# A change to a kernel

A Trainium2 kernel in raw Bass. Each change is traced through the code before it is run; then its result is given, and at the end why.

## The inputs

From the reference program:

~~~python
D_MODEL = 1024
BATCH = 1
SEQ = 256
DEPTH = 2
N_A = DEPTH // 2
N_B = DEPTH - N_A
D_FF = 2816
LRU_WIDTH = D_MODEL
LRU_BLOCKS = 4
LRU_BW = LRU_WIDTH // LRU_BLOCKS
CONV_W = 4
LRU_C = 8.0
N_HEADS = 16
HEAD_DIM = 64
D_ATTN = N_HEADS * HEAD_DIM
Q_BLOCK = 128
EPS = 1e-6
GRID_W = 64
CTX_LEN = 256
FOUR_GROUPS = 4
FOUR_GC = D_MODEL // 8
FOUR_WIDTH = FOUR_GROUPS * FOUR_GC
NA_HEADS = 8
NA_HEAD_DIM = D_MODEL // 16
NA_WIDTH = NA_HEADS * NA_HEAD_DIM
NA_WIN_ROWS = 8
NA_WIN_COLS = 16
POOL_SIZES = (2, 4, 8, 16)
POOL_GC = D_MODEL // len(POOL_SIZES)
MLP_HIDDEN = 4 * D_MODEL
N_MOD = 6
RMS_EPS = 1e-6
N_EVEN = (DEPTH + 1) // 2
N_ODD = DEPTH // 2
_drawn_inputs = setup_inputs
def setup_inputs(seed=0):
    out = dict(first_inputs(seed))
    for name, value in second_inputs(seed + 1).items():
        if name != "x":
            out[name + "_2"] = value
    return out
def setup_inputs(seed=0):
    import zlib
    import numpy as np
    out = dict(_drawn_inputs(seed))
    spreads = {}
    factors = {'ffn1_norm': 8.0,
     'mix_norm': 4.568,
     'a_b_r': 8.0,
     'a_b_i': 8.0,
     'kv_norm': 5.112,
     'k_norm': 8.0,
     'q_norm': 8.0,
     'ffn2_norm': 8.0,
     'norm1_g_2': 7.466,
     'norm2_g_2': 14.7,
     'q_norm_g_2': 24.853,
     'k_norm_g_2': 8.0,
     'rpb_2': 64.0,
     'pool_scale_2': 28.168}
    for name, (base, spread) in spreads.items():
        noise = np.random.default_rng([zlib.crc32(name.encode()), seed]).standard_normal(out[name].shape)
        drawn = base * np.exp(spread * noise) if base else spread * noise
        out[name] = __import__('jax').numpy.asarray(drawn.astype(out[name].dtype))
    for name, factor in factors.items():
        out[name] = (out[name] * factor).astype(out[name].dtype)
    return out
~~~

## The kernel

This version passes the check below. Parts that the changes do not touch are left out, as marked.

~~~python
from contextlib import ExitStack
import numpy as np
from concourse import bass, mybir
F32 = mybir.dt.float32
F32R = mybir.dt.float32r
ALU = mybir.AluOpType
ACT = mybir.ActivationFunctionType
AX_X = mybir.AxisListType.X
P = 128
D = 1024
T = 256
NC = D // P
# ... lines 13 to 16 left out
CONV = 4
HD = 64
EPS = 1e-6
# ... lines 20 to 23 left out
AHEAD = 6
FFU = 4 * FFS + 2
MODG = 6
PHASES = [("ffn0", FFU), ("rec", 8), ("gate", 8), ("r", 2), ("i", 2), ("wout", 8), ("ffn1", FFU),
          ("k", 8), ("v", 8), ("ffn2", FFU), ("q", 8), ("wo", 8), ("ffn3", FFU),
          ("fq2", 8), ("k2", 4), ("v2", 4), ("four", 2), ("woe", 8), ("mlp0", 4 * MLS),
          ("pool", 2), ("mlp1", 4 * MLS)]
AT = {}
_n = 0
for _name, _count in PHASES:
    AT[_name] = _n
# ... lines 35 to 37 left out
SMALL = ["ffn1_0", "ffn1_1", "mix_0", "mix_1", "kv", "ffn2_0", "ffn2_1", "n1_0", "n1_1", "n2_0", "n2_1",
# ... lines 39 to 52 left out
OPS = {n: i for i, n in enumerate("ffn0 mix0 y ffn1 kv ffn2 mix1 att ffn3 even mixed mlp0 pooled mlp1".split())}
ACC = {n: i for i, n in enumerate("ffn0 rec gate r i wout ffn1 k v ffn2 q wo ffn3 fq2 k2 v2 woe mlp0 pool mlp1".split())}
RD = {n: i for i, n in enumerate("ffn0 rec gate wout ffn1 k v ffn2 q wo ffn3 fq2 k2 v2 woe mlp0 pool mlp1".split())}
NORMS = "start ffn0 wout ffn1 ctx ffn2 wo ffn3 woe mlp0 pool".split()
NRM = {n: i for i, n in enumerate(NORMS)}
# ... lines 58 to 60 left out
STEPS = {"ffn0": 0, "ffn1": FFS, "ffn2": 2 * FFS, "ffn3": 3 * FFS, "mlp0": 4 * FFS, "mlp1": 4 * FFS + MLS}
class Signals:
    def __init__(self, sem):
# ... lines 64 to 82 left out
        self.ms_ready = sem("ms_ready")
        self.root_ready = sem("root_ready")
# ... lines 85 to 156 left out
def build(nc, stream, x_in, ctx_in, small, consts, late, cnt, tab, out):
    with ExitStack() as es:
# ... lines 159 to 176 left out
        buf5 = sb("buf5", NC * (T + CONV - 1))
        psum = es.enter_context(nc.psum_tensor("psum", [P, 8, 512], F32))
# ... lines 179 to 188 left out
        pad = buf5[:, :].rearrange("p (k t) -> p k t", k=NC)
        t2, sil, h32 = buf5[:, 0:512], buf5[:, 512:768], buf5[:, 768:1280]
        mod_rows = buf5[0:4, 1280:1792]
        ms, root_t = nrm[:, 0:512], nrm[:, 512:1024]
        head_rs = buf5[:, 1536:2048]
# ... lines 194 to 213 left out
        S = Signals(sem)
# ... lines 215 to 235 left out
        def _(pool):
            gp = nc.gpsimd
            def sum_squares(n):
                for b in range(1, 4):
# ... lines 240 to 243 left out
                    gp.tensor_tensor(a, a, buf[4][:, half(b)], ALU.add).then_inc(S.pool_sum, 1)
                pool.wait_ge(S.pool_sum, 3 * n + 3)
                gp.tensor_tensor(buf[4][:, 0:T], buf[4][:, 0:T], buf[4][:, T:2 * T], ALU.add).then_inc(S.ssq_ready, 1)
            pool.wait_ge(S.hi_ready, 4)
            pool.dma_start(cst[:, CC["tri"]:], consts[:, CC["tri"]:]).then_inc(S.mixer_consts_in, 16)
            for n, name in enumerate(NORMS):
                if name == "ctx":
                    pool.dma_start(buf[3][:, :], ctx_in).then_inc(S.ctx_in, 16)
                if name == "woe":
                    pool.wait_ge(S.acc_ready, 4 * ACC["ffn3"] + 4)
                    pool.dma_start(buf5[:, 0:NLATE], late).then_inc(S.late_in, 16)
# ... lines 255 to 262 left out
        def _(act):
            sc = nc.scalar
            nxt = [0]
            def split_hi(c, i=0):
# ... lines 267 to 271 left out
                sc.activation(w_hi[:, u], raw[:, u], ACT.Copy).then_inc(S.hi_ready, 1)
            def pump_to(last):
                while nxt[0] <= min(last, UNITS - 1):
                    split_hi(nxt[0])
                    nxt[0] += 1
# ... lines 277 to 282 left out
            def square(n, src, b):
                if b == 0 and n:
                    act.wait_ge(S.ms_psum, n)
                sc.activation(buf[4][:, half(b)], src[:, half(b)], ACT.Square).then_inc(S.sq_ready, 1)
            def root(n):
                act.wait_ge(S.ms_ready, n + 1)
                sc.activation(root_t[:, 0:T], ms[:, 0:T], ACT.Sqrt).then_inc(S.root_ready, 1)
            def gain_operand(gain, name, norm=True, early=0):
                for b in range(4):
                    x_updated(name, b)
                    for k in (2 * b, 2 * b + 1):
                        sc.activation(u_hi[:, k, 0:T], x[:, k, :], ACT.Identity, scale=col(gain, k))\
                          .then_inc(S.operand_hi, 1)
                    if norm:
                        square(NRM[name], x_t, b)
                pump_to(early - 1)
                if norm:
                    root(NRM[name])
            def norm_only(name):
                for b in range(4):
                    x_updated(name, b)
                    square(NRM[name], x_t, b)
                root(NRM[name])
            def buffer_operand(src, ready, base=0):
                for b in range(4):
                    act.wait_ge(ready, base + b + 1)
                    sc.activation(u_hi[:, 2 * b:2 * b + 2, 0:T], ck(src)[:, 2 * b:2 * b + 2, :], ACT.Copy)\
                      .then_inc(S.operand_hi, 2)
            def swiglu(name):
                c0, h0, g0 = AT[name], STEPS[name], MODG * int(name[3])
                def copy_rows(g):
                    act.wait_ge(S.mod_rows, g + 1)
                    if not isinstance(g, int) or g:
                        act.wait_ge(S.mod_turned, g)
                    sc.activation(mod_rows, psum[0:4, 6, :], ACT.Copy).then_inc(S.mod_copied, 1)
                def hidden(j, par, c, i=0, n_units=4, rows=None):
                    act.wait_ge(S.up_scaled, h0 + j + 1)
                    sc.activation(sil, t2[:, 0:T], ACT.Silu).then_inc(S.gated, 1)
                    for n in range(min(n_units, 2)):
                        split_hi(c + n, i)
                    act.wait_ge(S.hid_f32, h0 + j + 1)
                    sc.activation(hid_hi[:, par, 0:T], h32[:, 0:T], ACT.Copy).then_inc(S.hid_hi_ready, 1)
                    if rows is not None:
                        copy_rows(rows)
                    for n in range(2, n_units):
                        split_hi(c + n, i)
                pump_to(c0 + AHEAD + 4)
                with act.Fori(0, (FFS - 2) // 4) as i:
                    for s in range(4):
                        hidden(4 * i + s, s % 2, c0 + 5 + 4 * s + AHEAD, 2 * i, rows=g0 + i if s == 1 else None)
                hidden(FFS - 2, 0, c0 + FFU - 5 + AHEAD)
                hidden(FFS - 1, 1, None, n_units=0, rows=g0 + MODG - 1)
                split_hi(c0 + FFU - 1 + AHEAD)
                nxt[0] = c0 + FFU + AHEAD
            def sqrelu(name):
                c0, h0 = AT[name], STEPS[name]
                assert nxt[0] == c0 + AHEAD
                def hidden(j, par):
                    act.wait_ge(S.hid_f32, h0 + j + 1)
                    sc.activation(hid_hi[:, par, :], h32, ACT.Copy).then_inc(S.hid_hi_ready, 1)
                pump_to(c0 + 1 + AHEAD)
                with act.Fori(0, (MLS - 2) // 2) as i:
                    for s in range(2):
                        c = c0 + 2 + 4 * s + AHEAD
# ... lines 347 to 351 left out
                nxt[0] = c0 + 4 * MLS - 6 + AHEAD
                pump_to(c0 + 4 * MLS - 5 + AHEAD)
                hidden(MLS - 2, 0)
                pump_to(c0 + 4 * MLS - 3 + AHEAD)
                hidden(MLS - 1, 1)
                pump_to(c0 + 4 * MLS - 1 + AHEAD)
            def head_norm(name, t, pieces, w):
                for b in range(pieces):
                    act.wait_ge(S.acc_read, 4 * RD["fq2" if name == "q2" else name] + b + 1 + (2 if name == "q2" else 0))
                    sc.activation(buf[4][:, half(b)], t[:, half(b)], ACT.Square).then_inc(S.head_sq, 1)
            def head_root(name, w):
                act.wait_ge(S.head_ms, HN[name] + 1)
                sc.activation(root_t[0:16, 0:w], ms[0:16, 0:w], ACT.Sqrt).then_inc(S.head_root, 1)
            act.wait_ge(S.params_in, 16)
            sc.activation(ty("cond", n=16), col("cond", n=16), ACT.Silu).then_inc(S.cond_silu, 1)
            act.wait_ge(S.cond_silu, 1)
            sc.activation(cond[:, :, 0:2], ty("cond", n=16).rearrange("p (k c) -> p k c", c=2), ACT.Copy).then_inc(S.cond_hi_ready, 1)
            act.wait_ge(S.lam_abs, 1)
            sc.activation(ty("e", n=NC), ty("negabs", n=NC), ACT.Exp).then_inc(S.lam_exp, 1)
            pump_to(1)
            for b in range(4):
                x_updated("start", b)
                for k in (2 * b, 2 * b + 1):
                    sc.activation(u_hi[:, k, 0:T], x[:, k, :], ACT.Identity, scale=col("ffn1_0", k))\
# ... lines 376 to 379 left out
            pump_to(AHEAD + 1)
            root(0)
            swiglu("ffn0")
            gain_operand("mix_0", "ffn0")
            pump_to(AT["rec"] + 7 + 3)
            xc = ck(buf[0])
            for b in range(4):
                act.wait_ge(S.acc_read, 4 * RD["rec"] + b + 1)
                for k in (2 * b, 2 * b + 1):
                    sc.activation(xc[:, k, :], pad[:, k, 0:T], ACT.Identity, bias=col("cb", k), scale=col("cw0", k))\
                      .then_inc(S.conv_first, 1)
            pump_to(AT["gate"] + 7)
            for b in range(4):
                act.wait_ge(S.conv_tap, NC * (CONV - 2) + 2 * b + 2)
                sc.activation(u_hi[:, 2 * b:2 * b + 2, T:2 * T], xc[:, 2 * b:2 * b + 2, :], ACT.Copy)\
                  .then_inc(S.xc_hi, 1)
            pump_to(AT["i"] + 1)
            for b in range(4):
                act.wait_ge(S.acc_read, 4 * RD["gate"] + b + 1)
                sc.activation(buf[1][:, half(b)], buf[1][:, half(b)], ACT.Gelu_apprx_tanh).then_inc(S.gelu_done, 1)
            r, ig, tn = ck(buf[2]), ck(buf[3]), ck(buf[4])
            for g, (dst, bias, name) in enumerate(((r, "br", "r"), (ig, "bi", "i"))):
                for k in range(NC):
                    act.wait_ge(S.acc_ready, 4 * ACC[name] + k // 2 + 1)
                    sc.activation(dst[:, k, :], bank2(4 * g + k // 2)[:, k % 2, :], ACT.Sigmoid, bias=col(bias, k))\
                      .then_inc(S.gates_read, 1)
            pump_to(AT["wout"] + 3)
            act.wait_ge(S.lam_ready, 2)
            act.wait_ge(S.ms_psum, NRM["ffn0"] + 1)
            act.wait_ge(S.gates_read, NC)
            for k in range(NC):
                sc.activation(tn[:, k, :], r[:, k, :], ACT.Tanh, scale=ty("sp8", k)).then_inc(S.lru_tanh, 1)
            act.wait_ge(S.lru_tanh, NC)
            for k in range(NC):
                sc.activation(r[:, k, :], r[:, k, :], ACT.Exp, scale=ty("nsp8", k)).then_inc(S.lru_decay, 1)
            for b in range(4):
                act.wait_ge(S.lru_m2, b + 1)
                sc.activation(buf[4][:, half(b)], buf[4][:, half(b)], ACT.Sqrt).then_inc(S.lru_sqrt, 1)
            buffer_operand(buf[1], S.lru_y)
            pump_to(AT["ffn1"] + AHEAD - 1)
            gain_operand("ffn2_0", "wout", early=AT["ffn1"] + AHEAD + 4)
            swiglu("ffn1")
            gain_operand("kv", "ffn1")
            pump_to(AT["v"] + 4)
            act.wait_ge(S.ms_psum, NRM["ffn1"] + 1)
            head_norm("k", buf[1], 4, T)
            head_root("k", T)
            pump_to(AT["ffn2"] + AHEAD - 1)
            act.wait_ge(S.acc_ready, 4 * ACC["v"] + 4)
            gain_operand("ffn1_1", "ffn1", norm=False)
            act.wait_ge(S.ctx_in, 16)
# ... lines 431 to 443 stand in the diff
            head_root("q", T)
            pump_to(AT["wo"] + 4)
            zs = [buf[3], buf[4]]
            sp_t = buf5
            n_att = 4 * STICK
            def decay_terms(g):
                act.wait_ge(S.z_masked, g + 1)
                if g:
                    act.wait_ge(S.cum_ready, g)
                sc.activation(sp_t[:, 0:n_att], zs[g % 2][:, 0:n_att], ACT.Abs).then_inc(S.z_abs, 1)
                act.wait_ge(S.z_abs, g + 1)
                sc.activation(sp_t[:, 0:n_att], sp_t[:, 0:n_att], ACT.Exp, scale=-1.0).then_inc(S.e_ready, 1)
                act.wait_ge(S.e_ready, g + 1)
                sc.activation(sp_t[:, 0:n_att], sp_t[:, 0:n_att], ACT.Ln, bias=1.0).then_inc(S.l_ready, 1)
            sc.preload_act_table_set("natural_log_exp_and_others")
            decay_terms(0)
            for g in range(4):
                if g < 3:
                    decay_terms(g + 1)
                act.wait_ge(S.w_arg, g + 1)
                sc.activation(zs[g % 2][:, 0:n_att], zs[g % 2][:, 0:n_att], ACT.Exp).then_inc(S.w_ready, 1)
                act.wait_ge(S.o_ready, g + 1)
                sc.activation(u_hi[:, 2 * g:2 * g + 2, 0:T], bank2(4), ACT.Copy).then_inc(S.operand_hi, 2)
            pump_to(AT["ffn3"] + AHEAD - 1)
            gain_operand("ffn2_1", "wo", early=AT["ffn3"] + AHEAD + 4)
            swiglu("ffn3")
            norm_only("ffn3")
            pump_to(AT["fq2"] + 3)
            buffer_operand(buf[3], S.full_ready, 0)
            pump_to(AT["k2"] + 2)
            act.wait_ge(S.ms_psum, NRM["ffn3"] + 1)
            head_norm("q2", buf[0][:, 1024:2048], 2, T)
            pump_to(AT["v2"] + 3)
            head_root("q2", T)
            act.wait_ge(S.head_sum, HN["q2"] + 1)
            head_norm("k2", buf[1], 4, 512)
            head_root("k2", 512)
            pump_to(AT["four"] + 1)
            for g in range(4):
                act.wait_ge(S.dft1, g + 1)
                if g >= 2:
                    act.wait_ge(S.dft2, g - 1)
                elif g == 0:
                    act.wait_ge(S.head_sum, HN["k2"] + 1)
                sc.activation(buf[4][:, 1024 + (g % 2) * 512:1536 + (g % 2) * 512], psum[:, 4 + g % 2, :], ACT.Copy)\
# ... lines 489 to 492 left out
                sc.activation(hid_hi[:, g % 2, 0:T], psum[:, 6, 0:T], ACT.Copy).then_inc(S.mixed_hi, 1)
                act.wait_ge(S.dft3, g + 1)
                sc.activation(u_hi[:, g, 0:T], psum[:, 7, 0:T], ACT.Copy).then_inc(S.operand_hi, 1)
            pump_to(AT["woe"] + 4)
            pt = [buf[0][:, 0:1024], buf5[:, 1024:2048]]
            def na_exp(n):
                act.wait_ge(S.na_max, n + 1)
                e = buf5[:, (n % 2) * 512:(n % 2) * 512 + 512]
                sc.activation(e, e, ACT.Exp, bias=ty("na", 4 * (n % 2) + 1), accum_out=ty("na", 4 * (n % 2) + 2))\
                  .then_inc(S.na_e, 1)
            def na_turn(n):
# ... lines 504 to 508 left out
                sc.activation(dst, psum[:, 2 + qt, :].rearrange("p (k q) -> p k q", k=4), ACT.Copy)\
                  .then_inc(S.na_tout, 1)
            def na_hi(m):
                act.wait_ge(S.na_o, 2 * m + 2)
                sc.activation(u_hi[:, 4 + m, 0:T], psum[:, 4 + m % 2, 0:T], ACT.Copy).then_inc(S.operand_hi, 1)
# ... lines 514 to 521 left out
            pump_to(AT["mlp0"] + AHEAD - 1)
# ... lines 523 to 526 left out
            for g in range(4):
                act.wait_ge(S.pooled, g + 1)
                sc.activation(u_hi[:, 2 * g:2 * g + 2, 0:T],
                              buf[g][:, 1088:1600].rearrange("p (k t) -> p k t", k=2), ACT.Copy)\
                  .then_inc(S.operand_hi, 2)
            pump_to(AT["mlp1"] + AHEAD - 1)
# ... lines 533 to 539 left out
        def _(dve):
# ... lines 541 to 543 left out
            def link(ins):
                chain[0] += 1
                ins.then_inc(S.dve_chain, 1)
                dve.wait_ge(S.dve_chain, chain[0])
# ... lines 548 to 551 left out
            def pump_to(last):
                while nxt[0] <= min(last, UNITS - 1):
                    split_lo(nxt[0])
                    nxt[0] += 1
            def acc_ready(name, b):
                dve.wait_ge(S.acc_ready, 4 * ACC[name] + b + 1)
            def inverse_root(m, r, y):
                link(ve.reciprocal(y, r))
                link(ve.scalar_tensor_tensor(r, y, -0.5, m, ALU.mult, ALU.mult))
                link(ve.tensor_tensor(r, r, y, ALU.mult))
                return ve.scalar_tensor_tensor(y, r, 1.5, y, ALU.add, ALU.mult)
            def rms(name):
                n = NRM[name]
                dve.wait_ge(S.ms_psum, n + 1)
                ve.tensor_scalar(ms[:, 0:T], psum[:, 7, 0:T], 1.0 / D, EPS, ALU.mult, ALU.add).then_inc(S.ms_ready, 1)
                dve.wait_ge(S.root_ready, n + 1)
                link(inverse_root(ms[:, 0:T], root_t[:, 0:T], rstd[:, :]))
            def update_x(name, coef=None):
                for b in range(4):
                    acc_ready(name, b)
                    if coef is None or isinstance(coef, float):
                        ins = ve.scalar_tensor_tensor(x_t[:, half(b)], psum[:, b, :], coef or 1.0, x_t[:, half(b)],
                                                      ALU.mult, ALU.add)
                    else:
                        for k in (2 * b, 2 * b + 1):
                            ins = ve.scalar_tensor_tensor(x[:, k, :], bank2(b)[:, k % 2, :], coef(k), x[:, k, :],
                                                          ALU.mult, ALU.add)
# ... lines 579 to 584 left out
            def update_and_operand(name, op, gain, coef):
                for b in range(5):
                    if b < 4:
                        acc_ready(name, b)
                        ve.scalar_tensor_tensor(x_t[:, half(b)], psum[:, b, :], coef, x_t[:, half(b)],
                                                ALU.mult, ALU.add).then_inc(S.acc_read, 1)
                    if b:
                        for k in (2 * b - 2, 2 * b - 1):
                            dve.wait_ge(S.operand_hi, NC * OPS[op] + k + 1)
                            ve.scalar_tensor_tensor(u_lo[:, k, 0:T], x[:, k, :], col(gain, k), u_hif[:, k, 0:T],
                                                    ALU.mult, ALU.subtract).then_inc(S.operand_ready, 1)
# ... lines 596 to 600 left out
            def full_norm(src, dst, gain, shift, done):
                for b in range(4):
                    link(ve.tensor_tensor(ck(dst)[:, 2 * b:2 * b + 2, :], src[:, 2 * b:2 * b + 2, :],
                                          over2(rstd[:, :]), ALU.mult))
                    for k in (2 * b, 2 * b + 1):
                        ins = ve.tensor_scalar(ck(dst)[:, k, :], ck(dst)[:, k, :], gain(k), shift(k),
                                               ALU.mult, ALU.add)
                    ins.then_inc(done, 1)
            def swiglu(name):
                c0, h0, g0 = AT[name], STEPS[name], MODG * int(name[3])
                l, j0 = int(name[3]) // 2, 4 * MODG * (int(name[3]) % 2)
                def hidden(j, par, c, i=0, n_units=4):
                    dve.wait_ge(S.up_ready, h0 + j + 1)
                    ve.tensor_tensor(t2.rearrange("p (k t) -> p k t", k=2), bank2(4 + par), over2(rstd[:, :]),
                                     ALU.mult).then_inc(S.up_scaled, 1)
                    if n_units:
                        split_lo(c, i)
                    dve.wait_ge(S.gated, h0 + j + 1)
                    ve.tensor_tensor(h32[:, 0:T], sil, t2[:, T:2 * T], ALU.mult).then_inc(S.hid_f32, 1)
                    if n_units > 1:
                        split_lo(c + 1, i)
                    dve.wait_ge(S.hid_hi_ready, h0 + j + 1)
                    ve.tensor_tensor(hid_lo[:, par, 0:T], h32[:, 0:T], hid_hif[:, par, 0:T], ALU.subtract)\
                      .then_inc(S.hid_ready, 1)
                    for n in range(2, n_units):
                        split_lo(c + n, i)
                pump_to(c0 + AHEAD + 4)
                with dve.Fori(0, (FFS - 2) // 4) as i:
                    for s in range(4):
                        hidden(4 * i + s, s % 2, c0 + 5 + 4 * s + AHEAD, 2 * i)
                        if s == 2:
                            modulation(l, j0 + 4 * i, g0 + i)
                hidden(FFS - 2, 0, c0 + FFU - 5 + AHEAD)
                hidden(FFS - 1, 1, None, n_units=0)
                split_lo(c0 + FFU - 1 + AHEAD)
                nxt[0] = c0 + FFU + AHEAD
            def last_modulation(f):
                modulation(f // 2, 4 * MODG * (f % 2) + 4 * MODG - 4, MODG * (f + 1) - 1)
            def modulation(l, j, g):
                dve.wait_ge(S.mod_turned, g + 1)
                where = bass.ds(j, 4) if not isinstance(j, int) else slice(j, j + 4)
                ve.tensor_reduce(mod[:, l, where, :], psum[:, 7, 0:16].rearrange("p (m t c) -> p m c t", m=4, t=2),
                                 AX_X, ALU.add).then_inc(S.mod_read, 1)
            def modulation_bias(l):
                dve.wait_ge(S.mod_read, 2 * MODG * (l + 1))
                bias = prm[:, COL["bmod"] + 48 * l:COL["bmod"] + 48 * (l + 1)].unsqueeze(2).broadcast_to([P, 48, 2])
                link(ve.tensor_tensor(mod[:, l, :, :], mod[:, l, :, :], bias, ALU.add))
# ... lines 648 to 651 left out
            def scale_gain(dst, l, n, gain, c=0):
                link(ve.scalar_tensor_tensor(ty(dst, n=NC), part(l, n, c=c), 1.0, col(gain, n=NC), ALU.add, ALU.mult))
            def sqrelu(name):
                c0, h0 = AT[name], STEPS[name]
                assert nxt[0] == c0 + AHEAD
                def hidden(j, par, c, i=0, last_step=False):
                    dve.wait_ge(S.up_ready, h0 + j + 1)
                    ve.tensor_scalar(t2, psum[:, 4 + par, :], 0.0, None, ALU.max).then_inc(S.up_scaled, 1)
                    dve.wait_ge(S.up_scaled, h0 + j + 1)
# ... lines 661 to 664 left out
                    dve.wait_ge(S.hid_hi_ready, h0 + j + 1)
                    ve.tensor_tensor(hid_lo[:, par, :], h32, hid_hif[:, par, :], ALU.subtract).then_inc(S.hid_ready, 1)
                    for n in range(0 if last_step else 2, 4):
                        split(c + n, i)
                last = min(c0 + 4 * MLS + AHEAD, UNITS)
# ... lines 670 to 672 left out
                pump_to(c0 + 1 + AHEAD)
                with dve.Fori(0, (MLS - 2) // 2) as i:
                    for s in range(2):
                        hidden(2 * i + s, s, c0 + 2 + 4 * s + AHEAD, i)
                hidden(MLS - 2, 0, c0 + 4 * MLS - 6 + AHEAD)
                hidden(MLS - 1, 1, c0 + 4 * MLS - 2 + AHEAD, last_step=True)
                nxt[0] = last
            def head_norm(name, t, chunks, w, gain, b0):
                n = HN[name]
                dve.wait_ge(S.head_sum, n + 1)
                ve.tensor_scalar(ms[0:16, 0:w], psum[0:16, HEAD_BANK[name], 0:w], 1.0 / HD, EPS, ALU.mult, ALU.add)\
                  .then_inc(S.head_ms, 1)
                dve.wait_ge(S.head_root, n + 1)
                inverse_root(ms[0:16, 0:w], root_t[0:16, 0:w], head_rs[0:16, 0:w]).then_inc(S.head_rs, 1)
# ... lines 687 to 694 left out
            link(ve.tensor_scalar(ty("relu", n=NC), col("lam", n=NC), -1.0, 0.0, ALU.mult, ALU.max))
            link(ve.tensor_scalar(ty("q", n=NC), col("lam", n=NC), 0.0, None, ALU.max))
            link(ve.tensor_tensor(ty("negabs", n=NC), ty("relu", n=NC), ty("q", n=NC), ALU.add))
# ... lines 698 to 702 left out
            pump_to(AHEAD + 1)
            rms("start")
            swiglu("ffn0")
            update_and_operand("ffn0", "mix0", "mix_0", 0.5)
            last_modulation(0)
            link(ve.memset(pad[:, :, 0:CONV - 1], 0.0))
            rms("ffn0")
# ... lines 710 to 712 left out
            link(ve.tensor_scalar(den, e, 2.0, None, ALU.add))
            link(ve.reciprocal(den, den))
            link(ve.tensor_tensor(q, e, den, ALU.mult))
            link(ve.tensor_tensor(q2, q, q, ALU.mult))
            link(ve.tensor_scalar(poly, q2, 1.0 / 15, None, ALU.mult))
            for m in (13, 11, 9, 7, 5, 3):
                link(ve.scalar_tensor_tensor(poly, poly, 1.0 / m, q2, ALU.add, ALU.mult))
            link(ve.scalar_tensor_tensor(poly, poly, 1.0, q, ALU.add, ALU.mult))
            link(ve.scalar_tensor_tensor(poly, poly, 2.0, ty("relu", n=NC), ALU.mult, ALU.add))
# ... lines 722 to 729 left out
            for tap in range(1, CONV):
                for k in range(NC):
# ... lines 732 to 735 left out
                    ve.scalar_tensor_tensor(xc[:, k, :], pad[:, k, tap:tap + T], col(f"cw{tap}", k), xc[:, k, :],
                                            ALU.mult, ALU.add).then_inc(S.conv_tap, 1)
# ... lines 738 to 748 left out
            pump_to(AT["wout"] + 3)
# ... lines 750 to 752 left out
                  .then_inc(S.mixed_in, 1)
            for b in range(4):
                dve.wait_ge(S.lru_decay, 2 * b + 2)
                dve.wait_ge(S.mixed_in, b + 1)
                link(ve.tensor_tensor(buf[0][:, half(b)], buf[2][:, half(b)], buf[2][:, half(b)], ALU.mult))
                ve.scalar_tensor_tensor(buf[4][:, half(b)], buf[0][:, half(b)], 1.0, buf[4][:, half(b)],
                                        ALU.add, ALU.mult).then_inc(S.lru_m2, 1)
            a, hs = ck(buf[2]), ck(buf[0])
            for b in range(4):
                dve.wait_ge(S.lru_sqrt, b + 1)
                link(ve.tensor_tensor(buf[3][:, half(b)], buf[3][:, half(b)], buf[4][:, half(b)], ALU.mult))
                for k in (2 * b, 2 * b + 1):
                    ins = ve.tensor_tensor_scan(hs[:, k, :], a[:, k, :], ck(buf[3])[:, k, :], 0.0, ALU.mult, ALU.add)
                link(ins)
                dve.wait_ge(S.gelu_done, b + 1)
                ve.tensor_tensor(buf[1][:, half(b)], buf[0][:, half(b)], buf[1][:, half(b)], ALU.mult)\
                  .then_inc(S.lru_y, 1)
# ... lines 770 to 776 stand in the diff
            last_modulation(1)
            modulation_bias(0)
            rms("ffn1")
            for dst, n, gain, c in (("G1", 1, "n1_0", 0), ("Gc", 1, "n1_0", 1), ("G2", 4, "n2_0", 0)):
                scale_gain(dst, 0, n, gain, c)
            pump_to(AT["v"] + 4)
            for b in range(4):
                acc_ready("k", b)
                ve.tensor_tensor(ck(buf[1])[:, 2 * b:2 * b + 2, :], bank2(b), over2(rstd[:, :]), ALU.mult)\
                  .then_inc(S.acc_read, 1)
            head_norm("k", buf[1], NC, T, "kg", 0)
            pump_to(AT["ffn2"] + AHEAD - 1)
            for b in range(4):
                acc_ready("v", b)
                ve.tensor_tensor(ck(buf[0])[:, 2 * b:2 * b + 2, :], bank2(4 + b), over2(rstd[:, :]), ALU.mult)\
                  .then_inc(S.acc_read, 1)
            gain_operand_lo("ffn2", "ffn1_1")
# ... lines 794 to 804 stand in the diff
                for k in (2 * b, 2 * b + 1):
                    ins = ve.tensor_scalar(ck(buf[3])[:, k, :], ck(buf[3])[:, k, :], ty("Gc", k), part(0, 0, k, 1),
                                           ALU.mult, ALU.add)
                ins.then_inc(S.ctx_full, 1)
            for b in range(4):
# ... lines 810 to 819 stand in the diff
                ve.tensor_tensor(ck(buf[0])[:, 2 * b:2 * b + 2, :], bank2(b), over2(rstd[:, :]), ALU.mult)\
                  .then_inc(S.acc_read, 1)
            head_norm("q", buf[0], NC, T, "qg", 4)
            pump_to(AT["wo"] + 4)
            n_att = 4 * STICK
            zs, sp_t = [buf[3], buf[4]], buf5
            def heads4(t):
                return t[:, 0:n_att].rearrange("p (h c) -> p h c", h=4)
            def mask_scores(g):
                dve.wait_ge(S.z_ready, g + 1)
                if g >= 2:
                    dve.wait_ge(S.o_ready, g - 1)
                if g == 0:
                    dve.wait_ge(S.mixer_consts_in, 16)
                ve.scalar_tensor_tensor(heads4(zs[g % 2]), psum[:, 0:4, 0:STICK], HD ** -0.5,
                                        stick.unsqueeze(1).broadcast_to([P, 4, STICK]), ALU.mult, ALU.add)\
                  .then_inc(S.z_masked, 1)
            def softplus(g):
                dve.wait_ge(S.l_ready, g + 1)
                ve.scalar_tensor_tensor(sp_t[:, 0:n_att], zs[g % 2][:, 0:n_att], 0.0, sp_t[:, 0:n_att],
                                        ALU.max, ALU.add).then_inc(S.sp_ready, 1)
            mask_scores(0)
            softplus(0)
            for g in range(4):
                if g < 3:
                    mask_scores(g + 1)
                dve.wait_ge(S.cum_ready, g + 1)
                ve.tensor_tensor(heads4(zs[g % 2]), heads4(zs[g % 2]), psum[:, 4:8, 0:STICK], ALU.subtract)\
                  .then_inc(S.w_arg, 1)
                if g < 3:
                    softplus(g + 1)
                dve.wait_ge(S.operand_hi, NC * OPS["att"] + 2 * g + 2)
                ve.tensor_tensor(u_lo[:, 2 * g:2 * g + 2, 0:T], bank2(4), u_hif[:, 2 * g:2 * g + 2, 0:T],
# ... lines 853 to 859 stand in the diff
            last_modulation(3)
            modulation_bias(1)
            rms("ffn3")
            full_norm(x, buf[3], lambda k: ty("G1", k), lambda k: part(0, 0, k), S.full_ready)
            buffer_operand_lo("even", buf[3])
            for dst, n, gain in (("H1", 1, "n1_1"), ("H2", 4, "n2_1")):
                scale_gain(dst, 1, n, gain)
            link(ve.tensor_tensor(ty("Gp", n=NC), part(1, 2), col("pscale", n=NC), ALU.mult))
            pump_to(AT["fq2"] + 7 + 3)
            for b in range(4):
                acc_ready("fq2", b)
                ve.tensor_copy(buf[0][:, half(b)], psum[:, b, :]).then_inc(S.acc_read, 1)
            pump_to(AT["k2"] + 3 + 2)
            for b in range(4):
                acc_ready("k2", b)
                ve.tensor_copy(buf[1][:, half(b)], psum[:, 4 + b, :]).then_inc(S.acc_read, 1)
# ... lines 876 to 900 left out
            for n in range(2):
                dve.wait_ge(tab_in[n], 16)
                w = tabs[n][:, 0:TABW].rearrange("p (e c) -> p e c", c=HD)
                ve.tensor_tensor(w, w, colmask.unsqueeze(1).broadcast_to([P, TABW // HD, HD]), ALU.add)\
                  .then_inc(S.tab_ready, 1)
            def na_scores(n):
                h, qt = n // 2, n % 2
                s = buf5[:, (n % 2) * 512:(n % 2) * 512 + 512]
# ... lines 909 to 914 left out
                ve.scalar_tensor_tensor(s[:, 0:T], psum[:, n % 2, 0:T], HD ** -0.5, tabs[h // 4][:, at:at + T],
                                        ALU.mult, ALU.add)
# ... lines 917 to 920 left out
                link(ve.tensor_reduce(ty("na", a), s, AX_X, ALU.max))
                ve.tensor_scalar(ty("na", a + 1), ty("na", a), -1.0, None, ALU.mult).then_inc(S.na_max, 1)
            def na_normalise(n):
                s = buf5[:, (n % 2) * 512:(n % 2) * 512 + 512]
                a = 4 * (n % 2)
                dve.wait_ge(S.na_e, n + 1)
                link(ve.reciprocal(ty("na", a + 3), ty("na", a + 2)))
# ... lines 928 to 940 left out
            pump_to(AT["mlp0"] + AHEAD - 1)
            update_x("woe", lambda k: part(0, 2, k))
            rms("woe")
# ... lines 944 to 947 left out
            rms("mlp0")
# ... lines 949 to 951 left out
            for g in range(4):
# ... lines 953 to 955 left out
                link(ve.tensor_tensor(u[:, :, 8:8 + T], x[:, 2 * g:2 * g + 2, :], over2(rstd[:, :]), ALU.mult))
                for k in range(2):
                    ins = ve.tensor_scalar(u[:, k, 8:8 + T], u[:, k, 8:8 + T], ty("H1", 2 * g + k),
                                           part(1, 0, 2 * g + k), ALU.mult, ALU.add)
                link(ins)
            dve.wait_ge(S.cnt_in, 16)
            for g in range(4):
# ... lines 963 to 965 left out
                for level in range(g + 1):
                    step = 1 << level
                    size -= step
                    link(ve.tensor_tensor(dst[:, :, 0:size], src[:, :, 0:size], src[:, :, step:step + size], ALU.add))
                    src, dst, other = dst, other, dst
                at = 8 - (1 << g)
                link(ve.tensor_tensor(src[:, :, at:at + T], src[:, :, at:at + T], over2(inv_cnt[:, g, :]), ALU.mult))
                pooled = buf[g][:, 1088:1600].rearrange("p (k t) -> p k t", k=2)
                if g % 2:
                    link(ve.tensor_copy(a[:, :, at:at + T], src[:, :, at:at + T]))
# ... lines 976 to 982 left out
            pump_to(AT["mlp1"] + AHEAD - 1)
            update_x("pool", lambda k: ty("Gp", k))
            rms("pool")
# ... lines 986 to 990 left out
        def _(pe):
# ... lines 992 to 998 left out
            def norm_sum(name):
                n = NRM[name]
                pe.wait_ge(S.ssq_ready, n + 1)
                if n == 0:
                    pe.wait_ge(S.consts_in, 16)
                if name[:3] == "ffn":
                    pe.wait_ge(S.mod_read, MODG * (int(name[3]) + 1))
                te.matmul(psum[:, 7, 0:T], ones, buf[4][:, 0:T], start=True, stop=True).then_inc(S.ms_psum, 1)
# ... lines 1007 to 1051 left out
                if q == 0 and not (isinstance(g, int) and g == 0):
                    pe.wait_ge(S.mod_copied, g)
                if q == 0 and not isinstance(g, int):
                    pe.wait_ge(S.mod_read, g - 1)
                for kk in range(2):
                    at = slice((c % RING) * UNIT + kk * 512, (c % RING) * UNIT + (kk + 1) * 512)
                    k = 2 * q + kk
                    ins = te.matmul(psum[0:4, 6, :], cond[:, k, :], w_hi[:, at], start=k == 0, stop=False,
                                    skip_group_check=True)
                    if kk == 0:
                        ins.then_inc(S.unit_used, 1)
                    ins = te.matmul(psum[0:4, 6, :], cond[:, k, :], w_lo[:, at], start=False, stop=k == NC - 1,
                                    skip_group_check=True)
                if q == 3:
                    ins.then_inc(S.mod_rows, 1)
            def turn_modulation():
# ... lines 1068 to 1077 stand in the diff
                def down(j, par, c, i=0, first=False, last=False):
                    pe.wait_ge(S.hid_ready, h0 + j + 1)
                    one_k(c, i, hid_hi[:, par, 0:T], hid_lo[:, par, 0:T], 0, first, last)
                if g0 == 0:
# ... lines 1082 to 1089 stand in the diff
                with pe.Fori(0, (FFS - 2) // 4) as i:
                    for s in range(4):
                        j, c = 2 + 4 * i + s, c0 + 9 + 4 * s
                        up(c, 2 * i, j, s % 2, h0)
                        modulate(c + 2, 2 * i, s, g0 + i + 1)
                        if s == 0:
                            turn_modulation()
                        down(j - 1, 1 - s % 2, c + 3, 2 * i)
                down(FFS - 1, 1, c0 + FFU - 1, last=True)
                pe.wait_ge(S.mod_copied, g0 + MODG)
                pe.wait_ge(S.mod_read, g0 + MODG - 1)
                turn_modulation()
            def sqrelu(name):
                c0, h0 = AT[name], STEPS[name]
                def down(j, par, c, i=0, first=False, last=False):
                    pe.wait_ge(S.hid_ready, h0 + j + 1)
                    for n in range(2):
                        one_k(c + n, i, hid_hi[:, par, n * T:(n + 1) * T], hid_lo[:, par, n * T:(n + 1) * T], 0,
                              first and n == 0, last and n == 1)
                up(c0, 0, 0, 0, h0, name)
                up(c0 + 2, 0, 1, 1, h0)
                down(0, 0, c0 + 4, first=True)
                with pe.Fori(0, (MLS - 2) // 2) as i:
                    for s in range(2):
                        j, c = 2 + 2 * i + s, c0 + 6 + 4 * s
                        up(c, i, j, s, h0)
# ... lines 1116 to 1138 left out
            swiglu("ffn0", "start")
            project("rec", "mix0", 0, lambda b: read("ffn0", b), hooks={1: lambda: norm_sum("ffn0")})
            pe.wait_ge(S.ms_ready, NRM["ffn0"] + 1)
# ... lines 1142 to 1153 left out
            project("wout", "y", 0)
            swiglu("ffn1", "wout")
# ... lines 1156 to 1159 left out
            project("k", "kv", 0, lambda b: read("ffn1", b), hooks={0: lambda: norm_sum("ffn1")})
            pe.wait_ge(S.ms_ready, NRM["ffn1"] + 1)
# ... lines 1162 to 1171 left out
            swiglu("ffn2", "ctx")
            project("q", "mix1", 0, lambda b: read("ffn2", b), hooks={1: lambda: norm_sum("ffn2")})
            qt_, kt_ = ck(buf[0]), ck(buf[1])
            pe.wait_ge(S.ms_ready, NRM["ffn2"] + 1)
            head_sums("q", buf[4], NC, T, lambda: None)
            head_spread("q", NC, T, 4)
            zs, sp_t = [buf[3], buf[4]], buf5
# ... lines 1179 to 1203 left out
            def attend(g):
                pe.wait_ge(S.w_ready, g + 1)
                for h in range(4):
# ... lines 1207 to 1211 left out
                    ins = te.matmul(dst[:, P:T], buf[2][:, D + f:D + f + HD], w[:, T:STICK], start=False, stop=True,
# ... lines 1213 to 1221 left out
            project("wo", "att", 0)
            swiglu("ffn3", "wo")
            norm_sum("ffn3")
            project("fq2", "even", 0, lambda b: read("ffn3", b))
# ... lines 1226 to 1256 left out
            dftc = buf5[:, 1024:1024 + 2 * P]
            def token_dft(g):
# ... lines 1259 to 1265 left out
                for qt in range(2):
                    at = qt * 512
                    ins = te.matmul(psum[:, 4 + g % 2, :], buf[4][:, at + g * P:at + (g + 1) * P],
                                    buf5[:, at:at + 512], start=qt == 0, stop=qt == 1)
# ... lines 1270 to 1290 left out
            pt = [buf[0][:, 0:1024], buf5[:, 1024:2048]]
# ... lines 1292 to 1300 left out
            def na_turn(n):
                qt = n % 2
                p = buf5[:, (n % 2) * 512:(n % 2) * 512 + 512]
# ... lines 1304 to 1328 left out
            norm_sum("woe")
            sqrelu("mlp0")
            norm_sum("mlp0")
            block_diagonal("pool", 0, 0, lambda n: operand("pooled", 2 * n + 1))
            norm_sum("pool")
            sqrelu("mlp1")
def weight_stream(w):
    units = np.zeros((UNITS, P, UNIT), np.float32)
    def k_in(m):
        return m.reshape(-1, P, D)
    def n_out(m):
        return m.reshape(NC, P, -1, P).transpose(2, 1, 0, 3).reshape(-1, P, D)
# ... lines 1341 to 1346 left out
        l, c0 = f // 2, AT[f"ffn{f}"]
# ... lines 1348 to 1359 left out
        c0 = AT[name]
# ... lines 1361 to 1368 left out
    whole = {"gate": a_in[:, :D], "rec": a_in[:, D:], "wout": w["a_w_out"][0], "k": w_kv[:, :D], "v": w_kv[:, D:],
             "q": w["b_w_q"][0], "wo": w["b_w_o"][0], "fq2": w_even[:, :D], "woe": w["w_out_even_2"][0]}
# ... lines 1371 to 1374 left out
    units[AT["k2"]:AT["k2"] + 4] = halves(w_even[:, D:D + 512])
    units[AT["v2"]:AT["v2"] + 4] = halves(w_even[:, D + 512:])
# ... lines 1377 to 1437 left out
def kernel(**inputs):
# ... lines 1439 to 1454 left out
    return got.reshape(P, NC, T).transpose(2, 1, 0).reshape(1, T, D)
~~~

## The check

Each version is built for the chip and then run in the instruction-level simulator with its race detector on. The run must end, and the outputs must be finite and agree with the reference within bounds. A version can fail by a data race, a semaphore race, a deadlock, NaN or inf, wrong values, a read of memory that it has not written, or a refusal by the build. The simulator fills memory that was never written with NaN and refuses most reads of bytes that still belong to an earlier tile. The race detector takes semaphore waits and drains, with what follows from them, as order. Queue order serves between TensorE's matmuls and transposes, except in the row-tile case below; on another engine it does not order a compute instruction's write after an earlier compute instruction's read, whatever the distance. It also counts as data races, when nothing orders them, two engines on one PSUM bank and 32-partition quadrant, reads included; two matmuls from different row tiles of one tiling mode into one bank and quadrant; and two Pool instructions in which different Q7 cores both read or both write the same 16 partitions, the cores being counted from each operand's start partition. A wait on an engine's compute instruction covers its earlier compute instructions. Most reads of SBUF or PSUM bytes last written under another tensor's name are refused, padding included.

## Change 1, to the kernel above

~~~diff
--- before.py
+++ after.py
@@ -431,13 +431,16 @@
             act.wait_ge(S.head_sum, HN["k"] + 1)
             for b in range(4):
                 square(NRM["ctx"], buf[3], b)
-            root(NRM["ctx"])
+            pump_to(AT["ffn2"] + AHEAD + 4)
+            act.wait_ge(S.ms_ready, NRM["ctx"] + 1)
+            sc.activation(root_t[:, T:2 * T], ms[:, T:2 * T], ACT.Sqrt).then_inc(S.root_ready, 1)
+            swiglu("ffn2")
+            gain_operand("mix_1", "ffn2")
+            pump_to(AT["q"] + 7)
             for b in range(4):
                 act.wait_ge(S.ctx_full, b + 1)
                 sc.activation(u_hi[:, 2 * b:2 * b + 2, T:2 * T], ck(buf[3])[:, 2 * b:2 * b + 2, :], ACT.Copy)\
                   .then_inc(S.ctx_hi, 1)
-            swiglu("ffn2")
-            gain_operand("mix_1", "ffn2")
             pump_to(AT["q"] + 7 + 3)
             act.wait_ge(S.ms_psum, NRM["ffn2"] + 1)
             head_norm("q", buf[0], 4, T)
@@ -770,7 +773,7 @@
             buffer_operand_lo("y", buf[1])
             pump_to(AT["ffn1"] + AHEAD - 1)
             update_and_operand("wout", "ffn1", "ffn2_0", 1.0)
-            pump_to(AT["ffn1"] + AHEAD + 3)
+            pump_to(AT["ffn1"] + AHEAD + 4)
             rms("wout")
             swiglu("ffn1")
             update_and_operand("ffn1", "kv", "kv", 0.5)
@@ -794,11 +797,17 @@
             for b in range(4):
                 dve.wait_ge(S.v_turned, b + 1)
                 ve.tensor_copy(buf[2][:, half(b)], psum[:, b, :]).then_inc(S.v_out, 1)
+            pump_to(AT["ffn2"] + AHEAD + 4)
             dve.wait_ge(S.ms_psum, NRM["ctx"] + 1)
-            ve.tensor_scalar(ms[:, 0:T], psum[:, 7, 0:T], 1.0 / D, EPS, ALU.mult, ALU.add).then_inc(S.ms_ready, 1)
+            ve.tensor_scalar(ms[:, T:2 * T], psum[:, 7, 0:T], 1.0 / D, EPS, ALU.mult, ALU.add).then_inc(S.ms_ready, 1)
+            swiglu("ffn2")
+            update_and_operand("ffn2", "mix1", "mix_1", 0.5)
+            last_modulation(2)
+            rms("ffn2")
+            pump_to(AT["q"] + 7)
             dve.wait_ge(S.root_ready, NRM["ctx"] + 1)
-            rc = ms[:, T:2 * T]
-            link(inverse_root(ms[:, 0:T], root_t[:, 0:T], rc))
+            rc = buf5[:, 1792:2048]
+            link(inverse_root(ms[:, T:2 * T], root_t[:, T:2 * T], rc))
             for b in range(4):
                 link(ve.tensor_tensor(ck(buf[3])[:, 2 * b:2 * b + 2, :], ck(buf[3])[:, 2 * b:2 * b + 2, :],
                                       over2(rc), ALU.mult))
@@ -810,10 +819,6 @@
                 dve.wait_ge(S.ctx_hi, b + 1)
                 ve.tensor_tensor(u_lo[:, 2 * b:2 * b + 2, T:2 * T], ck(buf[3])[:, 2 * b:2 * b + 2, :],
                                  u_hif[:, 2 * b:2 * b + 2, T:2 * T], ALU.subtract).then_inc(S.ctx_lo, 1)
-            swiglu("ffn2")
-            update_and_operand("ffn2", "mix1", "mix_1", 0.5)
-            last_modulation(2)
-            rms("ffn2")
             pump_to(AT["q"] + 7 + 3)
             for b in range(4):
                 acc_ready("q", b)
@@ -853,7 +858,7 @@
                                  ALU.subtract).then_inc(S.operand_ready, 2)
             pump_to(AT["ffn3"] + AHEAD - 1)
             update_and_operand("wo", "ffn3", "ffn2_1", 1.0)
-            pump_to(AT["ffn3"] + AHEAD + 3)
+            pump_to(AT["ffn3"] + AHEAD + 4)
             rms("wo")
             swiglu("ffn3")
             update_x("ffn3", 0.5)
@@ -1068,10 +1073,11 @@
                 for m in range(4):
                     ins = te.transpose(psum[:, 7, 4 * m:4 * m + 4], mod_rows[:, m * P:(m + 1) * P], ident[0:4, 0:4])
                 ins.then_inc(S.mod_turned, 1)
-            def up(c, i, j, par, h0, op=None):
+            def up(c, i, j, par, h0, op=None, between=lambda: None):
                 if not isinstance(j, int) or j >= 2:
                     pe.wait_ge(S.up_scaled, h0 + j - 1)
                 all_k(c, i, bank2(4 + par)[:, 0, :], op)
+                between()
                 all_k(c + 1, i, bank2(4 + par)[:, 1, :]).then_inc(S.up_ready, 1)
             def swiglu(name, norm):
                 c0, h0, g0 = AT[name], STEPS[name], MODG * int(name[3])
@@ -1082,8 +1088,7 @@
                     pe.wait_ge(S.cond_ready, 1)
                 for q in range(4):
                     modulate(c0 + q, 0, q, g0)
-                up(c0 + 4, 0, 0, 0, h0, name)
-                norm_sum(norm)
+                up(c0 + 4, 0, 0, 0, h0, name, between=lambda: norm_sum(norm))
                 up(c0 + 6, 0, 1, 1, h0)
                 pe.wait_ge(S.ms_ready, NRM[norm] + 1)
                 down(0, 0, c0 + 8, first=True)
~~~

### Trace

1. Hunks in order.
   - ACT, context norm: `root(NRM["ctx"])` becomes a pump to `AT["ffn2"] + AHEAD + 4` and a Sqrt from `ms[:, T:2*T]` to `root_t[:, T:2*T]`. `swiglu("ffn2")` and `gain_operand("mix_1", "ffn2")` move ahead of the `ctx_full` waits, and a pump to `AT["q"] + 7` is added.
   - DVE after `wout`: the pump goes from `AHEAD + 3` to `AHEAD + 4`.
   - DVE, context: a pump is added. The mean square goes to `ms[:, T:2*T]`, ffn2 and its rms come before the inverse root, and `rc` moves to `buf5[:, 1792:2048]`.
   - DVE: the old place of `swiglu("ffn2")` is removed.
   - DVE after `wo`: the pump goes from `AHEAD + 3` to `AHEAD + 4`.
   - PE: `up` gains `between`, and `norm_sum(norm)` runs between units c0+4 and c0+5 (PSUM bank 7).

2. Context Sqrt on ACT. NORMS gives start 0, ffn0 1, wout 2, ffn1 3, ctx 4, ffn2 5. ACT waits `ms_ready` for 5 and then raises `root_ready` to 5. `root(5)` inside `gain_operand("mix_1", "ffn2")` waits `ms_ready` for 6, which `rms("ffn2")` on DVE raises, and `root_ready` becomes 6. The counts keep their order on both engines.

3. Does ffn2 spoil the context values held over it? `rms("ffn2")` writes `ms[:, 0:T]` and `root_t[:, 0:T]`. The held values sit at T to 2T of each, so they are disjoint. The k head norm uses 0:T on 16 rows. `rstd` during ffn2 is the one from `rms("ffn1")`, since DVE next writes it in `rms("ffn2")`, after ffn2; the context inverse root writes only `rc` and root_t. This holds up.

4. `rc` at buf5 columns 1792 to 2047, of 8 * 259 = 2072. `t2`, `sil` and `h32` end at 1280, and `mod_rows` is 1280 to 1791. `head_rs` with w = T covers 1536 to 1791. There is no overlap with ffn2's live pieces. The first write is `ve.reciprocal(y, r)` into `rc`, linked before `r * y` reads it. It is a legal VectorE SBUF operand, and written before read.

5. `buf[3]` over ffn2: `square` and the Pool sums use `buf[4]`, and the update touches `x_t` and `u[..., 0:T]`. The context stays intact until DVE normalises it. ACT then waits `ctx_full`, and DVE waits `ctx_hi`. Neither wait is circular: DVE raises `ctx_full` 1 to 4 before its first `ctx_hi` wait. The reader of `u_hi[..., T:2*T]` is in omitted PE lines.

6. The pumps around ffn2. ACT and DVE both pump to `AT["ffn2"] + AHEAD + 4` = c0+10 before the norm handshake. `swiglu` on both then repeats a pump to the same c0+10, which does nothing. After it `nxt` is c0+FFU+6 = q+6, so `pump_to(AT["q"] + 7)` adds units q+6 and q+7 on both. The two engines agree unit for unit here.

7. PE's moved `norm_sum`. Unit c0+4's products precede it, then c0+5 follows, and the wait `ms_ready` still comes after `up(c0 + 6, ...)`. Bank 7 is apart from bank 4, which holds the up group. The chain of the modulation rows in bank 6 is not touched either. `norm_sum` needs `ssq_ready` from Pool, which needs only ACT's squares of x. For ffn1 those squares are issued in `gain_operand("ffn2_0", "wout", early=...)` before its pump, so PE can deliver `ms_psum` 3.

8. DVE's pump after `wout`. On DVE the order is `pump_to(AT["ffn1"] + AHEAD - 1)`, `update_and_operand("wout", ...)`, `pump_to(AT["ffn1"] + AHEAD + 4)`, `rms("wout")`. With AHEAD = 6 and c0 = AT["ffn1"], the first pump leaves `nxt` at c0+6, and the second runs `split_lo` for c0+6, +7, +8, +9 and, new, c0+10. Question: has ACT made the high part of c0+10 by then?

9. ACT over the same stretch: `pump_to(AT["ffn1"] + AHEAD - 1)`, then `gain_operand("ffn2_0", "wout", early=AT["ffn1"] + AHEAD + 4)`. Inside it, `pump_to(early - 1)` is `pump_to(c0 + 9)`, so the last unit split is c0+9. Next comes `root(NRM["wout"])`, which starts with `act.wait_ge(S.ms_ready, 3)`. The split of c0+10 is issued only afterwards, by `pump_to(c0 + AHEAD + 4)` at the head of `swiglu("ffn1")`. The diff does not alter `early`.

10. Who can raise `ms_ready` to 3? `rms("start")` gives 1 and `rms("ffn0")` gives 2. `rms("wout")` is the third, and on DVE it stands after `split_lo(c0 + 10)`. Head norms raise `head_ms` instead. Nothing else can release ACT.

11. Does `split_lo` wait on `split_hi` of its unit? Its body is among the omitted lines. What is printed: ACT writes `w_hi[:, u]` as a converted copy of `raw[:, u]` and raises `hi_ready` once per unit. PE multiplies with `w_hi` and `w_lo` as a two-part split, and the visible low parts (`u_lo`, `hid_lo`) subtract the high part after waiting for it. A low part of c0+10 is the raw value minus that unit's high part, so it needs the count that ACT's split of c0+10 raises. The former pump bounds fit this: DVE `AHEAD + 3` against ACT `early - 1` = `AHEAD + 3`.

12. The cycle then is: DVE in `split_lo(c0 + 10)` waits for ACT's hi of c0+10. ACT, in `root`, waits `ms_ready` 3. DVE writes that only after the split. ACT's queue is strict FIFO according to the Trainium skill's engine pages, so the later split cannot pass the blocked Sqrt. PE gets as far as `pe.wait_ge(S.ms_ready, 3)` after c0+7 and frees nothing that helps.

13. The `wo` hunk repeats the fault: ACT has `early=AT["ffn3"] + AHEAD + 4`, so it splits to c0+9 before `root(NRM["wo"])`, while DVE now pumps to c0+10 before `rms("wo")`. It would stall the same way, but ffn1 comes earlier.

14. Weighing. The ffn2 reordering and `rc` close. The one-unit mismatch between DVE's pump and ACT's `early - 1` is met on every schedule, in the first layer, before any context code. The only support not printed is the wait inside `split_lo`. The forecast is that the kernel stops there, with ACT and DVE waiting on each other.

Verdict before the run: it deadlocks (chance of passing: 6 in 100).

### Result

The version deadlocked.

~~~text
DeadlockException: Deadlock detected!
simulate(): machine quiescent with 13 timeline(s) still parked — deadlock:
  Core 0: DVE waits for ACT, ACT waits for DVE.
  The program has branches, so an instruction said to be still to come may never run.
  Core 0: DVE is stuck at I-2408 (TensorTensor, kernel.py:554): hi_ready (Sem108) is 128 and must be >= 129. ACT I-677 (Activation, kernel.py:272) would add 1, but comes 2 instructions after I-674, where ACT is stuck; 159 more instructions would add to it.
  Core 0: ACT is stuck at I-674 (Activation, kernel.py:289): ms_ready (Sem119) is 2 and must be >= 3. DVE I-2410 (TensorScalarPtr, kernel.py:569) would add 1, but comes 1 instruction after I-2408, where DVE is stuck; 8 m
~~~

## Trying a fix

Steps 8 to 12 found this. DVE I-2408 needs `hi_ready` 129; ACT, stuck at I-674, would raise it at I-677. ACT needs `ms_ready` 3 from DVE I-2410. ACT's `early` must reach `AHEAD + 5`; step 13's `ffn3` call needs the same, and the new DVE pumps stay.

~~~diff
--- before.py
+++ after.py
@@ -418,5 +418,5 @@
             buffer_operand(buf[1], S.lru_y)
             pump_to(AT["ffn1"] + AHEAD - 1)
-            gain_operand("ffn2_0", "wout", early=AT["ffn1"] + AHEAD + 4)
+            gain_operand("ffn2_0", "wout", early=AT["ffn1"] + AHEAD + 5)
             swiglu("ffn1")
             gain_operand("kv", "ffn1")
@@ -469,5 +469,5 @@
                 sc.activation(u_hi[:, 2 * g:2 * g + 2, 0:T], bank2(4), ACT.Copy).then_inc(S.operand_hi, 2)
             pump_to(AT["ffn3"] + AHEAD - 1)
-            gain_operand("ffn2_1", "wo", early=AT["ffn3"] + AHEAD + 4)
+            gain_operand("ffn2_1", "wo", early=AT["ffn3"] + AHEAD + 5)
             swiglu("ffn3")
             norm_only("ffn3")
~~~

`pump_to(early - 1)` now reaches c0+10 before `root`, matching DVE, and the later pump in `swiglu` adds nothing. The new risk is that c0+10 waits for a ring slot; if that slot belongs to c0+4 or c0+5, PE uses both before its `ms_ready` wait. ACT's squares precede the pump. A fault in the reordered context part, hidden until now, is the remaining doubt; the printed ranges and counts speak against it. Chance of passing: 86 in 100.

The patched version passed the check.

The patched version passed the simulator's check and was not run on a chip. The patch cures the fault: ACT splits c0+10 before its Sqrt in both calls, and the change stays whole. It gives up having that Sqrt ahead of this split. Returning both DVE pumps to `AHEAD + 3` would be another place. Neither hunk was tested alone. The ring slot in the forecast rests on left-out lines.

## Why change 1 failed

The deciding rule is that an engine whose head instruction waits holds all behind it, so an increment placed later in that queue cannot arrive while it waits. The message shows this on both engines, and the Trainium skill's TensorE page agrees, giving ScalarE and VectorE strict FIFO queues. Before the change, DVE's lower bound protected these lines: both engines ended at c0+9. A chip would hang too (not run).

The trace in hindsight. The forecast was right, and steps 8 to 10 decided it. Step 7 is too narrow in saying that `norm_sum` needs only squares of x: for `ctx` they are squares of `buf[3]`, and for `start` PE also waits for `consts_in`. Step 11 rested on the left-out body of `split_lo`, inferred from the visible high and low pairs; the message's `hi_ready` wait settles it. Step 13's second stall at `wo` was not reached in the failing run; the patched version has equal bounds there. Its pass reports no failure in the ffn2 reordering of steps 2 to 6 or the moved `norm_sum` of step 7. Step 5 left the reader of `u_hi[..., T:2*T]` open, and that pass settles it for the simulator only.

To carry over. When a change moves one engine's prefetch bound before a handshake, compare it as a unit number with the bound the partner engine reaches before its own wait in that handshake, including off-by-one forms such as `early - 1`. The engine that waits for the units must not go past the last unit that its partner makes before that wait.
